# A change to a kernel

A Trainium2 kernel in raw Bass. Each change is traced through the code before it is run; then its result is given, and at the end why.

## The inputs

From the reference program:

~~~python
D_MODEL = 1024
BATCH = 1
SEQ = 512
DEPTH = 1
GRID_W = 64
CTX_LEN = 256
D_FF = 2816
MACARON_WEIGHT = 0.5
S5_WIDTH = 512
S5_GROUP = 16
S5_GROUPS = S5_WIDTH // S5_GROUP
S5_STATE = 64
GLA_HEADS = 4
GLA_DK = 64
GLA_DV = 128
GLA_KEY = GLA_HEADS * GLA_DK
GLA_VAL = GLA_HEADS * GLA_DV
GLA_GATE_RANK = 16
GLA_GATE_NORM = 16.0
GLA_CHUNK = 64
N_DIR = 2
N_BRANCH = 2
N_MOD = 9
RMS_EPS = 1e-6
D_IN = S5_WIDTH + 2 * GLA_KEY + 2 * GLA_VAL + N_DIR * GLA_GATE_RANK + N_BRANCH * D_MODEL
kernel_name = 'hybrid_s5_gla_macaron_dit_layer'
f32 = jnp.float32
~~~

The reference program's inputs, by name, type and shape:

~~~text
x: float32 [1, 512, 1024]
c: float32 [1, 1024]
ctx: float32 [1, 256, 1024]
c_ctx: float32 [1024]
ada_w: float32 [1, 1024, 9216]
ada_b: float32 [1, 9216]
ffn1_norm: float32 [1, 1024]
ffn1_w_gate: float32 [1, 1024, 2816]
ffn1_w_up: float32 [1, 1024, 2816]
ffn1_w_down: float32 [1, 2816, 1024]
mix_norm: float32 [1, 1024]
w_in: float32 [1, 1024, 4128]
s5_lambda_re: float32 [1, 2, 32, 64]
s5_lambda_im: float32 [1, 2, 32, 64]
s5_log_dt: float32 [1, 2, 32]
s5_b_re: float32 [1, 2, 32, 64, 16]
s5_b_im: float32 [1, 2, 32, 64, 16]
s5_c_re: float32 [1, 2, 32, 16, 64]
s5_c_im: float32 [1, 2, 32, 16, 64]
s5_d: float32 [1, 512]
s5_glu_w: float32 [1, 512, 512]
s5_glu_b: float32 [1, 512]
s5_out: float32 [1, 512, 1024]
gla_gate_up: float32 [1, 2, 16, 256]
gla_gate_b: float32 [1, 2, 256]
gla_norm: float32 [1, 512]
gla_out: float32 [1, 512, 1024]
w_o: float32 [1, 1024, 1024]
ffn2_norm: float32 [1, 1024]
ffn2_w_gate: float32 [1, 1024, 2816]
ffn2_w_up: float32 [1, 1024, 2816]
ffn2_w_down: float32 [1, 2816, 1024]
final_norm: float32 [1024]
~~~

## The kernel

This version passes the check below. Parts that the changes do not touch are left out, as marked.

~~~python
from contextlib import ExitStack
import math
import numpy as np
import concourse.bass as bass
from concourse import mybir
F32 = mybir.dt.float32
F32R = mybir.dt.float32r
I32 = mybir.dt.int32
ALU = mybir.AluOpType
ACT = mybir.ActivationFunctionType
AX = mybir.AxisListType
P = 128
D = 1024
KD = D // P
FF = 2816
NL, NC = 512, 256
NT = NL + NC
# ... lines 18 to 70 left out
PARTS1, FFN1_JOBS = _parts([(1, SEG, False, False), (NSEG - 1, SEG, True, False), (1, TAIL, False, True)])
PARTS2, SEG0_JOBS = _parts([(1, SEG, False, False)])
PAIRS = (FF // P - SEG) // 2
LAST_AHEAD = 6
LAST_ORDER = [("down", 0, e) for e in range(KD)] + [("down", 1, e) for e in range(LAST_AHEAD)] + [("sum", 0, 0)] +\
    [("down", 1, e) for e in range(LAST_AHEAD, KD)] + [("sum", 1, 0)]
# ... lines 77 to 83 stand in the diff
PRODUCTS = ("p1", "p7", "p6", "p4", "p5", "p2", "p3")
NPROD = len(PRODUCTS)
RAW_BLOCK = {"p1": (0, 0), "p4": (1, 1), "p2": (0, 1)}
SUMS = ("p7", "p5", "p6", "p3")
SUMS_FOR = {"p7": 1, "p6": 4, "p5": 4, "p3": 4}
BY_DVE = ("p6", "p5")
# ... lines 90 to 93 left out
ADA_START = 2
ADA_RING = 2
# ... lines 96 to 99 left out
def ada_added(g, k):
    return sum(KD * ada_vecs(q) for q in range(ADA_START, g)) + k * ada_vecs(g)
# ... lines 102 to 104 left out
def fold_width(g):
    return D if ada_vecs(g) == 2 else D // 2
def folds_made(g):
    return FOLDS * (g - ADA_START)
def is_folded(g):
    return ADA_START < g < ADA_MIX
STRIP = 32
# ... lines 112 to 114 left out
def ada_summed(nth):
    return ADA_START if nth == 0 else None if nth == 1 else ADA_START + nth - 1
# ... lines 117 to 144 left out
NADA = 9 * KD
# ... lines 146 to 236 left out
def build(nc, a, out):
# ... lines 238 to 245 left out
    def place(name, shape, dt, at=None):
        size = int(np.prod(shape[1:])) * 4
        off = top[0] if at is None else at
        t = nc.alloc_sbuf_tensor_at(name, shape, dt, offset=off)
        if at is None:
            top[0] += (size + 63) // 64 * 64
        assert off + size <= nc.sbuf_usable_end, (name, off + size)
        return t
    KB = 1024
# ... lines 255 to 260 left out
    h_hi = place("h_hi", [P, KD, NT], F32R)
# ... lines 262 to 267 left out
    mod = place("mod", [P, NADA, 2], F32)
    amul = place("amul", [P, 3, KD, 2], F32)
# ... lines 270 to 283 left out
    scratch_at = top[0]
# ... lines 285 to 289 left out
    fold_sb = place("fold_sb", [P, D], F32, at=fold_at)
# ... lines 291 to 293 left out
    ada_at = (nc.sbuf_usable_end - 4 * (ADA_RING + 2) * D) // 64 * 64
    ada_w = place("ada_w", [P, ADA_RING, D], F32, at=ada_at)
    ada_acc = place("ada_acc", [P, 2, D], F32, at=ada_at + 4 * ADA_RING * D)
    vecs = place("vecs", [P, P], F32, at=ada_at + 4 * ADA_RING * D)
    m = [scratch_at]
# ... lines 299 to 320 left out
    twice = place("twice", [P, P], F32, at=x_at + 18 * KB)
    m[0] += 2 * KB
# ... lines 323 to 328 left out
    kz = place("kz", [P, NL], F32, at=x_at + 2 * KB)
    qz = [place("qz0", [P, 2, NL], F32, at=x_at + 4 * KB), place("qz1", [P, 2, NL], F32, at=ut_at + 8 * KB)]
    ke = place("ke", [P, NT], F32, at=x_at + 8 * KB)
    ket = place("ket", [P, 6, P], F32, at=x_at + 11 * KB)
    at_sb = place("at_sb", [P, 2, 4, P], F32, at=x_at + 14 * KB)
    s_cur = place("s_cur", [P, 2, 2, DV], F32, at=x_at + 22 * KB)
    s_st = place("s_st", [P, 2, 8, DV], F32, at=ut_at)
    g_a = [place("g_a0", [P, NT], F32, at=stream_at), place("g_a1", [P, NT], F32, at=stream_at + 12 * KB)]
    g_b = place("g_b", [P, NT], F32, at=stream_at + 3 * KB)
    g_c = place("g_c", [P, NT], F32, at=stream_at + 6 * KB)
    g_d = place("g_d", [P, NT], F32, at=stream_at + 9 * KB)
    v_t = place("v_t", [P, 4, NT], F32, at=ut_at)
    gate_buf = place("gate_buf", [P, 2, NL], F32, at=v_at + 8 * KB)
    stream2 = [place(f"stream2_{b}", [P, 3, 4, P], F32, at=o)
               for b, o in enumerate((u_at + 8 * KB, *(o_at + 6 * KB * n for n in range(Y_BUFFERS - 1))))]
# ... lines 344 to 350 left out
    y_hi = place("y_hi", [P, 4, NL], F32R, at=xs_at + 8 * KB)
    y_lo = place("y_lo", [P, 4, NL], F32R, at=xs_at + 16 * KB)
# ... lines 353 to 355 left out
    mb = place("mb", [P, KD, NL], F32, at=h_at + 16 * KB)
    yb_hi = place("yb_hi", [P, 4, NL], F32R, at=h_at + 32 * KB)
    yb_lo = place("yb_lo", [P, 4, NL], F32R, at=h_at + 40 * KB)
    gate_a = place("gate_a", [P, KD, NL], F32, at=scratch_at)
    m_hi = place("m_hi", [P, KD, NL], F32R, at=scratch_at)
    m_lo = place("m_lo", [P, KD, NL], F32R, at=v_at + 8 * KB)
    x_in = place("x_in", [P, 6, D], F32, at=h_at)
    quarter_at = ((h_at + 32 * KB, h_at + 40 * KB), (scratch_at + 32 * KB, scratch_at + 24 * KB), (ada_at, h_at + 40 * KB))
    ada_q = [[place(f"ada_q{b}_{g}", [P, KD, QW], F32, at=quarter_at[b][g]) for g in range(2)] for b in range(3)]
    squares = place("squares", [P, 6, D], F32, at=scratch_at)
    scaled = place("scaled", [P, KD, NT], F32, at=scratch_at)
    ada_row = place("ada_row", [P, 2, 2 * QW], F32, at=ada_at + 4 * ADA_RING * D)
    cs_wide = place("cs_wide", [P, KD, STRIP], F32, at=ada_at + 4 * ADA_RING * D + 4 * KB)
    def quarter_tile(g, q):
        return ada_q[q if q < 3 else 1][g]
    s5p = [s5_at]
    def prep(name, shape):
        t = place(name, shape, F32, at=s5p[0])
        s5p[0] += (int(np.prod(shape[1:])) * 4 + 63) // 64 * 64
        assert s5p[0] <= ada_at, name
        return t
    bm = prep("bm", [P, NDIR, 8, GC])
# ... lines 378 to 395 left out
    assert scratch_at + 40 * KB <= s5_at + 4 * KB
    lam_in = place("lam_in", [DG, 2, P], F32, at=s5t_at + 4 * KB)
    out_sb = place("out_sb", [P, 4, D], F32, at=h_at)
    xg = place("xg", [P, KD, NL], F32, at=h_at + 16 * KB)
    st_at = s5_at + 2 * NT * 4
    tx_hi = place("tx_hi", [P, 2, HK, HT], F32R, at=st_at)
    tx_lo = place("tx_lo", [P, 2, HK, HT], F32R, at=st_at + 8 * KB)
    part_sb = place("part_sb", [P, 2, 3, HT], F32, at=st_at + 16 * KB)
    assert st_at + 22 * KB <= ada_at
    wsum = place("wsum", [P, 2, 2, HK * P], F32, at=ada_at)
    def t_hi(i):
        return h_hi[:, HK * i:HK * i + HK, NL:NT] if i < 2 else tx_hi[:, i - 2, :, :]
# ... lines 408 to 491 left out
    with ExitStack() as es:
# ... lines 493 to 503 left out
        ada_here = [sem(f"ada_here{s}") for s in range(ADA_RING)]
# ... lines 505 to 507 left out
        acc_ok = sem("acc_ok")
# ... lines 509 to 553 left out
        xn_ok = sem("xn_ok")
        h_hi_ok = sem("h_hi_ok")
        h_ok = sem("h_ok")
# ... lines 557 to 644 left out
        def ada_src(g, k):
            return a["ada_w"][0][P * k:P * k + P, g * D:g * D + D]
        def ada_slot_free(g, k):
            before = KD * g + k - ADA_RING
            return ada_added(before // KD, before % KD + 1)
        @block.sync
        def _(sp):
# ... lines 652 to 657 left out
            def ada_tile(g, k, first=False):
                s = k % ADA_RING
# ... lines 660 to 667 left out
            def first_unit(v):
                sp.dma_start(raw(v, KD, P), first_src[v % 2][:, :, P * (v // 2):P * (v // 2) + P]).then_inc(w_here[v], 16)
            ada_cols_src = a["ada_w"][0].rearrange("(k p) c -> p k c", p=P)
            def quarter(q):
                for g in (1, 0):
# ... lines 673 to 680 stand in the diff
            quarter(2)
            sp.wait_ge(row_made, 3)
            quarter(3)
            def s5_batch(i):
                sp.wait_ge(s5_in_used, i + 1)
# ... lines 686 to 694 left out
            def ffn(first, pre, parts, with_ada):
# ... lines 696 to 698 left out
                def seg(part, i):
# ... lines 700 to 705 left out
                    for v in range(2 * tiles):
# ... lines 707 to 712 left out
                        if with_ada and part.segs + i == 0:
                            if v == 3:
                                sp.wait_ge(row_made, 4)
                            for k in ((), (), (), (0, 1), (), (2, 3), (4,), (5, 6))[v]:
                                ada_tile(ADA_START, k, k < ADA_RING)
# ... lines 718 to 720 left out
                    for v in range(part.downs):
                        if part.segs + i == 0:
                            for k in ((7,) if with_ada else (), () if with_ada else (5, 6), () if with_ada else (7,), ())[v]:
                                ada_tile(ADA_START if with_ada else ADA_MIX + 1, k)
# ... lines 725 to 742 left out
            def y_matrices(n):
# ... lines 744 to 747 left out
                for g in range(4):
                    lags = bass.AP(k_scr.tensor, (b * P + STRIP * g) * 15 * GC, [[GC, CH], [15 * GC, GC], [1, P]])
# ... lines 750 to 761 left out
            sp.wait_ge(xn_ok, 2 * KD)
# ... lines 763 to 823 left out
            for q in range(8):
                n = UNIT["wo"] + q
                unit(n, w_o[:, :, P * q:P * q + P], raw(n % 4, KD, P))
                for k in ((0,), (1,), (), (), (2,), (3,), (4,), (5, 6, 7))[q]:
                    ada_tile(ADA_MIX, k, k < ADA_RING)
# ... lines 829 to 859 left out
        def _(pool):
            pool.sem_inc(w_split, 4)
# ... lines 862 to 886 left out
                pool.tensor_scalar(side[:, 1, :, :], src, 1.0, 1.0, ALU.mult, ALU.mult)
                pool.wait_ge(hi_made, n + 1)
                pool.tensor_tensor(side[:, 0, :, :], src, hi.bitcast(F32), ALU.subtract).then_inc(w_split, 1)
            def ffn(units, jobs, parts_, fresh):
                def seg(part, i):
                    js = Seg(jobs + part.jobs, part.tiles, part.side)
# ... lines 893 to 900 stand in the diff
                                user = JOB["wo_b"] + v
                            pool.wait_ge(job_done, i * part.jseg + (user + 1))
                        parts(n % 4, part.tiles * P * part.per_down if v >= 2 * part.tiles else 1024, i * part.useg + (n + 1))
                for part in parts_:
                    for i in range(part.reps):
                        seg(part, i)
            ffn(UNIT["ffn1"], JOB["ffn1"], PARTS1, True)
            n = UNIT["q0"]
            while n < UNIT["ffn2"]:
                if n == UNIT["k"]:
                    pool.wait_ge(h_ok, KD + 3)
# ... lines 912 to 942 left out
        def _(pe):
# ... lines 944 to 975 left out
            def keep_busy(n):
                for _ in range(n):
                    pe.matmul(ctx_(JOB["ffn1"])[:, 0:P], ident[:, :], ident[:, :], start=True, stop=True)
            def row_products(q, g):
# ... lines 980 to 983 left out
                for k in range(KD):
                    r = STRIP * (k % 4)
                    last = pe.matmul(lat(j)[r:r + STRIP, QW * g:QW * g + QW], cs_wide[:, k, :], quarter_tile(g, q)[:, k, :],
# ... lines 987 to 989 left out
            def turn_rows(q, groups=(1, 0)):
                j = JOB["open"]
                pe.wait_ge(row_ok, q + 2 - (q == 0 and groups == (1,)))
                for g in groups:
                    for c in range(2):
                        at = 8 * q + 4 * g + 2 * c
                        last = pe.matmul(ctx_(j)[:, at:at + 2], ada_row[:, q % 2, QW * g + P * c:QW * g + P * c + P], strip_eye[:, 0:2],
# ... lines 997 to 1017 left out
                turn_x(t)
            turn_vecs()
            for t in range(4, 6):
                turn_x(t)
            turn_lambda()
# ... lines 1023 to 1039 stand in the diff
                if v % 2 == 0:
                    if v == 0:
                        pe.wait_ge(s5_in, i * (16 * 14) + 16 * 14)
                        for d in range(NDIR):
                            for q in range(2):
                                c = (2 * d + q) * P
# ... lines 1046 to 1049 left out
                else:
                    lag0 = h % 2
                    for g in range(4):
                        last = pe.matmul(lat(j)[STRIP * g:STRIP * g + GC, 0:P], bb[:, h % 2, 4 * (h // 2) + g, :],
# ... lines 1054 to 1114 left out
            def first_jobs(units, jobs):
                def part_hi(v, k, c):
                    wh, wl = wv((units + v) % 4, KD, P)
                    for r, st in enumerate((wl, wh)):
                        pe.matmul(lat(jobs + v)[:, c], st[:, k, :], h_hi[:, k, c], start=(k == 0 and r == 0), stop=False)
# ... lines 1120 to 1124 left out
                for h, c in enumerate(HALF):
                    rounded = (h_hi_ok, 2 * KD) if h == 0 else (hb_hi_ok, 0)
                    ready = (h_ok, 2 * KD) if h == 0 else (hb_ok, 0)
# ... lines 1128 to 1146 left out
            def ffn(units, jobs, parts, n, norms, act_base):
                two = n == NT
                def seg(part, i):
# ... lines 1150 to 1156 left out
                    def joint_hi(v, k):
                        pe.wait_ge(h_hi_ok, KD * norms + k + 1)
                        wh, wl = wv((u0 + v) % 4, KD, P)
                        for r, st in enumerate((wl, wh)):
                            for q in range(2):
                                pe.matmul((lat, ctx_)[q](js.gu(v))[:, 0:384], st[:, k, :],
                                          h_hi[:, k, 384 * q:384 * q + 384], start=(k == 0 and r == 0), stop=False)
                    def joint_lo(v, k):
                        pe.wait_ge(h_ok, KD * norms + k + 1)
                        wh = wv((u0 + v) % 4, KD, P)[0]
                        for q in range(2):
                            last = pe.matmul((lat, ctx_)[q](js.gu(v))[:, 0:384], wh[:, k, :],
                                             h_lo[:, k, 384 * q:384 * q + 384], start=False, stop=(k == KD - 1))
                        if k == KD - 1:
                            last.then_inc(job_done, 1)
# ... lines 1172 to 1174 left out
                    def joint_step(vs, k):
                        for v in vs:
                            joint_hi(v, k)
                        for v in vs:
                            joint_lo(v, k)
# ... lines 1180 to 1187 stand in the diff
                        joint_step((2,), 0)
                        turn_rows(1)
                        joint_step((2,), 1)
                        joint_step((0,), 2)
                        row_products(2, 1)
                        row_products(2, 0)
                        joint_step((1,), 2)
                        turn_rows(2)
                        joint_step((2,), 2)
                        joint_step((0, 1, 2), 3)
                        row_products(3, 1)
                        row_products(3, 0)
                        joint_step((0,), 4)
                        turn_rows(3)
                        joint_step((1, 2), 4)
                        joint_step((0, 1, 2), 5)
                        joint_step((0, 1, 2), 6)
                        joint_step((0, 1, 2), 7)
                    for v in range(joint, 2 * tiles):
# ... lines 1207 to 1217 left out
                        for k in range(KD):
                            if v == 0 and part.segs == 0:
                                terms.append((h_ok, KD * norms + k + 1))
                            if two:
                                mv = [(h_hi[:, k, 384 * q:384 * q + 384], h_lo[:, k, 384 * q:384 * q + 384],
                                       (lat, ctx_)[q](j)[:, 0:384]) for q in range(2)]
                            else:
                                mv = [(h_hi[:, k, 0:NL], h_lo[:, k, 0:NL], lat(j))]
                            terms.append((wh[:, k, :], wl[:, k, :], mv))
                        if two and nth == 0 and v == 2 * tiles - 1:
                            def sums_between(k, r):
                                n = 3 * (k - 2) + r
                                if n == 0:
                                    slot_free(js.down(2))
                                    pe.wait_ge(acc_ok, ada_added(ADA_START, KD))
                                if 0 <= n < 2 * KD:
                                    ada_sum(ada_ctx_cols(js.gu(v - 1)), ADA_START, n)
# ... lines 1235 to 1317 left out
            def tall_terms(name, q, j, toks, c=P):
# ... lines 1319 to 1321 left out
                for k in range(KD):
                    mv = [(h_hi[:, k, 0:NL], h_lo[:, k, 0:NL], lat(j)[0:c, :])]
                    if toks == NT:
                        mv.append((h_hi[:, k, NL:NT], h_lo[:, k, NL:NT], ctx_(j)[0:c, 0:NC]))
# ... lines 1326 to 1331 left out
            def input_part(p):
# ... lines 1333 to 1338 left out
                split_mm([(wh[:, k, :], wl[:, k, :], [(h_hi[:, k, c], h_lo[:, k, c], lat(j)[:, 0:c.stop - c.start])])
                          for k in range(KD)]).then_inc(job_done, 1)
            def latents(name, q, j, c, k0, k1):
                wh, wl = wv((UNIT[name] + q) % 4, KD, c)
                for k in range(k0, k1):
                    for r, (st, h) in enumerate(((wl, h_hi), (wh, h_lo), (wh, h_hi))):
# ... lines 1345 to 1347 left out
            def contexts(name, q, j, c, k0, k1):
                wh, wl = wv((UNIT[name] + q) % 4, KD, c)
                for k in range(k0, k1):
                    pe.wait_ge(hc_ok, k + 1)
                    for r, (st, h) in enumerate(((wl, h_hi), (wh, h_lo), (wh, h_hi))):
# ... lines 1353 to 1358 left out
            def low_rank_hi(k, o, c):
                side = wv(UNIT["glr"] % 4, KD, 4 * RANK)[1]
                pe.matmul(o, side[:, k, :], h_hi[:, k, c], start=(k == 0), stop=(k == KD - 1), skip_group_check=True)
# ... lines 1362 to 1365 left out
            for k in range(KD):
                pe.wait_ge(h_hi_ok, KD + k + 1)
# ... lines 1368 to 1377 left out
                pe.wait_ge(h_ok, KD + k + 1)
# ... lines 1379 to 1728 left out
        def _(act):
            own = [0]
            def link(ins):
                own[0] += 1
                ins.then_inc(act_own, 1)
                act.wait_ge(act_own, own[0])
# ... lines 1735 to 1758 left out
            act.activation(root[:, :], root[:, :], ACT.Sqrt, bias=eps[:, :], scale=1.0 / D).then_inc(root_ok, 1)
            j = JOB["vec"]
            is_done(act, j)
            act.activation(vt[:, :], lat(j)[:, 0:P], ACT.Copy).then_inc(slot_read[j % 4], 2)
            was_read(act, j)
            for v, row in enumerate((104, 112)):
                ins = act.activation(cs_wide[:, :, v], vt[:, row:row + 8], ACT.Silu)
            ins.then_inc(cond_ok, 1)
            for v, row in enumerate((104, 112)):
                ins = act.activation(cs[:, :, v], vt[:, row:row + 8], ACT.Silu)
            ins.then_inc(cond_ok, 1)
            def s5_trig():
# ... lines 1771 to 1774 left out
                act.activation(s5t[:, 11, :], s5t[:, 10, :], ACT.Sin, bias=halfpi[:, :], scale=-1.0).then_inc(s5_act, 1)
            act.wait_ge(small_in, 16 * SMALL)
            act.activation(s5t[:, 1, :], s5t[:, 0, :], ACT.Exp).then_inc(s5_act, 1)
            for q in range(QUARTERS):
                for g in (1, 0) if q == 0 else (0,):
                    act.wait_ge(row_made, q + 2 - g)
                    if q >= 2:
                        act.wait_ge(cols_made, q)
                    c = slice(QW * g, QW * g + QW) if q == 0 else slice(0, 2 * QW)
# ... lines 1784 to 1790 stand in the diff
                act.wait_ge(b_out, i * 64 + 16 * (f + 1))
                if f == 0:
                    cv = ctx_(j).rearrange("p (d q c) -> p d q c", d=NDIR, q=2)
                    for o, q, sg in ((cm, 0, nsgn), (cms, 1, sgn)):
                        act.activation(o[:, :, :, :].rearrange("p d g c -> p d (g c)"), cv[:, :, q, :], ACT.Copy,
                                       scale=sg[:, 0:1])
                act.activation(bt_sb[:, :, :].rearrange("p g c -> p (g c)"), lat(j), ACT.Copy)\
# ... lines 1798 to 1809 left out
            def last_root(h):
                j = last_job("sum", h)
                is_done(act, j)
                act.activation(root[:, 2 * h:2 * h + 2], ps[:, last_bank("sum", h), 0:2], ACT.Sqrt, bias=eps[:, :], scale=1.0 / D)\
                    .then_inc(slot_read[j % 4], 1)
            def ada_tile(g, k):
                s = k % ADA_RING
                act.wait_ge(acc_ok, ada_slot_free(g, k))
                act.dma_start(ada_w[:, s, :], ada_src(g, k)).then_inc(ada_here[s], 16)
            def fold_copies(g):
                act.wait_ge(acc_ok, ada_added(g, KD))
                if g > ADA_START + 1:
                    act.wait_ge(folded, folds_made(g - 1))
                t, w = ada_vec(g, 0), fold_width(g)
                other = ada_vec(g, 1) if ada_vecs(g) == 2 else t[:, w:D]
                act.activation(fold_sb[0:64, 0:w], t[64:P, 0:w], ACT.Copy)
                act.activation(fold_sb[64:P, 0:w], other[0:64, 0:w], ACT.Copy).then_inc(fold_copied, 1)
            def fold_copies_again(g):
                act.wait_ge(folded, folds_made(g) - 1)
                t, w = ada_vec(g, 0), fold_width(g) // 2
                for r in (0, 64):
                    act.activation(fold_sb[r:r + 32, 0:w], t[r + 32:r + 64, 0:w], ACT.Copy)
                    last = act.activation(fold_sb[r + 32:r + 64, 0:w], t[r:r + 32, w:2 * w], ACT.Copy)
                last.then_inc(fold_copied, 1)
            def ffn(jobs, parts, n, act_base, blocks_of_h=None, tile_hi=None):
                def seg(part, i):
                    js = Seg(jobs + part.jobs, part.tiles, part.side)
                    g = ADA_START + part.segs + i
                    for f in range(part.tiles):
# ... lines 1839 to 1844 left out
                        if n == NT and ADA_START < g < ADA_MIX:
# ... lines 1846 to 1857 left out
                        if by_banks(part, f):
                            act.wait_ge(gu_half_ok, 1)
                            act.activation(*(t[:, 0, :] for t in (dst, src)), ACT.Copy).then_inc(act_half_ok, 1)
                            dst, src = (t[:, 1, :] for t in (dst, src))
                        act.wait_ge(gu_ok, i * SEG + (act_base + part.segs * SEG + f + 1))
                        act.activation(dst, src, ACT.Copy).then_inc(act_hi_ok, 1)
# ... lines 1864 to 1869 left out
                    if n == NT and ADA_START < g < ADA_MIX:
# ... lines 1871 to 1876 left out
            for g in range(4):
                act.dma_start(dg5[STRIP * g:STRIP * g + GC, :], a["s5_d"][0].rearrange("(b g c) -> g c b", g=4, c=GC)[g],
# ... lines 1879 to 1888 left out
            act.activation(root[:, 0:4], rows_lat(), ACT.Sqrt, bias=eps[:, :], scale=1.0 / D).then_inc(root_lat, 1)
# ... lines 1890 to 1897 left out
            for k in range(KD):
                act.wait_ge(xn_ok, KD + k + 1)
                act.activation(h_hi[:, k, 0:NL], gu[:, k % 2, 0:NL], ACT.Identity, bias=mod[:, 24 + k, 0:1])\
                    .then_inc(h_hi_ok, 1)
# ... lines 1902 to 1906 left out
            act.activation(root[:, 4:6], rows_ctx(), ACT.Sqrt, bias=eps[:, :], scale=1.0 / D).then_inc(root_ctx, 1)
# ... lines 1908 to 1911 left out
            def evac_tokens(j, dst, n, rows, scale=1.0):
                is_done(act, j)
                ins = act.activation(w_major(dst[:, 0:NL]), row_major(lat(j)[0:rows, :]), ACT.Copy, scale=scale)
                if n == NT:
                    ins = act.activation(dst[:, NL:NT], ctx_(j)[0:rows, 0:NC], ACT.Copy)
                ins.then_inc(slot_read[j % 4], 1)
            for q in range(2):
                evac_tokens(JOB[f"q{q}"], qt[:, q, :], NL, P, DK ** -0.5)
            for k in range(KD):
                act.wait_ge(xnc_ok, k + 1)
                act.activation(h_hi[:, k, NL:NT], gu[:, k % 2, NL:NT], ACT.Identity, bias=mod[:, 24 + k, 1:2])\
# ... lines 1923 to 1927 left out
            act.activation(w_major(glr[0:64, 0:384]), src[:, :, 0:48], ACT.Copy)
            act.activation(w_major(glr[64:P, 0:P]), src[:, :, 48:64], ACT.Copy)
            act.activation(glr[64:P, P:384], ctx_(j)[0:64, 0:NC], ACT.Copy).then_inc(slot_read[j % 4], 1)
            for q in range(2):
                evac_tokens(JOB["k"] + q, kt[:, q, :], NT, P)
            def softplus(p):
# ... lines 1934 to 1937 left out
                act.activation(g[:, :].rearrange("p (b c) -> p b c", b=2), both(GJ["z", p], 384), ACT.Abs,
                               bias=vt[:, 124 + 2 * (p % 2) + p // 2:125 + 2 * (p % 2) + p // 2]).then_inc(z_abs, 1)
                act.wait_ge(z_abs, p + 1)
                link(act.activation(g[:, :], g[:, :], ACT.Exp, scale=-1.0))
                act.activation(g[:, :], g[:, :], ACT.Ln, bias=ones[:, 0:1]).then_inc(z_a, 1)
            def decays(p):
                act.wait_ge(z_d, p + 1)
                gv = g_c[:, :].rearrange("p (c t) -> p c t", t=LC)
                act.activation(g_a[p % 2][:, 0:NL], g_b[:, 0:NL], ACT.Exp, scale=1.0 / 16)
                link(act.activation(decay[:, p % 2, :], gv[:, :, (LC - 1 if p % 2 == 0 else 0)], ACT.Exp, scale=1.0 / 16))
                act.activation(g_b[:, 0:NL], g_b[:, 0:NL], ACT.Exp, scale=-1.0 / 16)
                act.activation(g_d[:, :], g_d[:, :], ACT.Exp, scale=1.0 / 16)
                act.activation(g_c[:, 0:NL], g_c[:, 0:NL], ACT.Exp, scale=1.0 / 16).then_inc(e_a, 1)
            def take_v(t):
                j = JOB["vt"] + t
                is_done(act, j)
                act.activation(v_sb[:, t, :], lat(j), ACT.Copy).then_inc(slot_read[j % 4], 1)
            def take_keys(p):
                j = GJ["ket", p]
                is_done(act, j)
                act.activation(ket[:, 0:4, :].rearrange("p t c -> p (t c)"), lat(j), ACT.Copy)
                act.activation(ket[:, 4:6, :].rearrange("p t c -> p (t c)"), ctx_(j)[:, 0:2 * P], ACT.Copy)\
                    .then_inc(slot_read[j % 4], 1)
            def take_u(p):
# ... lines 1962 to 1965 left out
                act.activation(u_t[:, q, :, c], by_place[:, ::-1, :], ACT.Copy).then_inc(slot_read[j % 4], 1)
            def take_out(p, parts=range(4)):
                for t in parts:
                    j = GJ["out", p] + t
                    is_done(act, j)
                    act.activation(o_sb[:, t, DV * (p - 1):DV * (p - 1) + 2 * DV].rearrange("p (b c) -> p b c", b=2),
                                   both(j, DV), ACT.Copy)\
                        .then_inc(slot_read[j % 4], 1)
                    was_read(act, j)
                    act.sem_inc(o_ok, 1)
# ... lines 1976 to 2006 left out
            act.activation(r_sb[:, 0, :], lat(GJ["r", 0]), ACT.Copy).then_inc(slot_read[GJ["r", 0] % 4], 1)
# ... lines 2008 to 2026 left out
            for name, b, j in CHUNK_JOBS:
# ... lines 2028 to 2032 left out
                elif name == "r":
                    act.activation(r_sb[:, R_ORDER[b], :], lat(j), ACT.Silu).then_inc(slot_read[j % 4], 1)
                    if b == 3:
                        act.wait_ge(o_rs, 1)
                        act.activation(oms[:, :], oms[:, :], ACT.Sqrt, bias=eps[:, :], scale=1.0 / DV).then_inc(o_rs, 1)
                else:
# ... lines 2039 to 2044 left out
                    act.activation(xs[:, 0:nctx, dgs], ctxs, ACT.Copy).then_inc(slot_read[j % 4], 1)
# ... lines 2046 to 2049 left out
            for c in range(4):
                was_read(act, CJ["ybt", c])
                act.activation(yb_hi[:, c, :], r_sb[:, c, :], ACT.Copy).then_inc(ybh_ok, 1)
# ... lines 2053 to 2058 left out
            for c in range(4):
# ... lines 2060 to 2064 left out
                act.activation(y32[:, c, :], turned(c), ACT.Copy).then_inc(yh_ok, 1)
            def gated(c):
                act.wait_ge(ya_ok, c + 1)
                act.activation(ya_hi[:, c, :], lat(MJ["glu", c]), ACT.Copy).then_inc(yah_ok, 1)
            for c in range(4):
                j = MJ["glu", c]
                is_done(act, j)
                act.activation(lat(j), lat(j), ACT.Sigmoid, bias=vt[:, 120 + c:121 + c]).then_inc(glu_sig, 1)
# ... lines 2073 to 2075 left out
            for t in range(KD):
                act.wait_ge(m32_ok, t + 1)
                act.activation(m_hi[:, t, :], lat(JOB["ma"] + t), ACT.Copy).then_inc(mh_ok, 1)
# ... lines 2079 to 2093 left out
            def hi_half(h, k):
                c = HALF[h]
                act.wait_ge((xn_ok, xnb_ok)[h], (2 * KD, 0)[h] + k + 1)
                act.activation(h_hi[:, k, c], xn_tile(k), ACT.Identity, bias=mod[:, 48 + k, 0:1])\
                    .then_inc((h_hi_ok, hb_hi_ok)[h], 1)
# ... lines 2099 to 2114 left out
            def copy_h(n):
                if n == 0:
                    act.wait_ge(hb_ok, KD)
                for b in range(2):
                    act.activation(odd_bank(1 - n, b), two(h_hi[:, HK * n:HK * n + HK, HT:2 * HT], b).bitcast(F32), ACT.Copy)                        .then_inc(h_copied, 1)
            def tile_hi(t):
                for b in range(2):
                    act.wait_ge(t_made, 2 * t + b + 1)
                    act.activation(two(t_hi(T_ORDER[t]), b), odd_bank(T_BANKS[t], b), ACT.Copy).then_inc(t_hi_ok, 1)
# ... lines 2124 to 2129 left out
            def copy_a21(q):
# ... lines 2131 to 2136 left out
                act.activation(ps[:, 3, :], raw_block(q, 1, 0), ACT.Copy).then_inc(a21_copied, 1)
# ... lines 2138 to 2141 left out
            def prepare(b):
# ... lines 2143 to 2146 left out
                if kind == "down":
                    raw_here(act, stage_unit("down", n) + i // 2)
                    act.activation(down_half(w_hi, b), raw_down(n, i), ACT.Copy).then_inc(block_hi, 1)
                else:
# ... lines 2151 to 2154 left out
                    act.activation(half_of(w_hi, b), block_source(n, i), ACT.Copy).then_inc(block_hi, 1)
            def group(q):
                m = q // 2
                def part(i, bank):
# ... lines 2159 to 2161 left out
                    act.activation(part_sb[:, q % 2, i, :], bank_of(q, bank), ACT.Copy).then_inc(part_ok, 1)
                def quarter(n):
                    t, h, src = quarters_of(q)[n]
                    c = slice(HT * h, HT * h + HT)
                    if q % 2 == 0:
                        if n < 3:
                            act.wait_ge(quarter_ok, 3 * q + n + 1)
                        else:
                            product_done(act, q, 6)
                        if n == 0 and m:
                            act.wait_ge(gated_ok, 4 * m)
                        act.activation(silu[:, t, c], src, ACT.Silu).then_inc(silu_ok, 1)
                    else:
                        act.wait_ge(gated_ok, 4 * m + n + 1)
                        act.activation(act_hi[:, 2 * (m % 2) + t, c], src, ACT.Copy).then_inc(gated_hi, 1)
# ... lines 2177 to 2198 left out
            for k in range(KD):
                last_square(0, k)
                act.activation(xg[:, k, HALF[0]], x[:, k, HALF[0]], ACT.Copy, scale=vt[:, 96 + k:97 + k]).then_inc(xg_ok, 1)
# ... lines 2202 to 2219 left out
        def _(dve):
            own = [0]
            def link(ins):
                own[0] += 1
                ins.then_inc(dve_own, 1)
                dve.wait_ge(dve_own, own[0])
            TT, TS, STT = dve.tensor_tensor, dve.tensor_scalar, dve.scalar_tensor_tensor
# ... lines 2227 to 2231 left out
            dve.memset(cs_wide[:, :, :], 0.0).then_inc(consts, 1)
# ... lines 2233 to 2238 left out
            dve.sem_inc(b_out, 16)
            dve.sem_inc(k_out, 16)
            for q in range(2):
                dve.sem_inc(c_out[q], 16)
            f = [s5t[:, q, :] for q in range(16)]
            dt, lr, li, th = f[1], f[2], f[3], f[6]
            def s5_lambda():
# ... lines 2246 to 2249 left out
                TS(lr, lam_cols(0), -1e-4, None, ALU.min).then_inc(slot_read[j % 4], 1)
            def s5_angle():
# ... lines 2252 to 2260 left out
                TS(th, f[6], PI_MAX, -PI_MAX, ALU.min, ALU.max).then_inc(s5_dve, 1)
# ... lines 2262 to 2265 left out
            def s5_roots():
                dve.wait_ge(s5_act, 4)
                dve.memset(pr[:, 0, :], 1.0)
                dve.memset(pis[:, 0, :], 0.0)
                TT(pr[:, 1, :], f[8], f[11], ALU.mult)
                link(TT(f[9], f[8], f[9], ALU.mult))
                link(TS(f[13], pr[:, 1, :], -1.0, None, ALU.add))
                link(TT(f[14], f[13], lr, ALU.mult))
                link(TT(f[15], f[9], li, ALU.mult))
                link(TT(f[14], f[14], f[15], ALU.add))
                TT(coef[:, 0, :], f[14], f[12], ALU.mult)
                link(TT(f[15], f[13], li, ALU.mult))
                link(TT(f[13], f[9], lr, ALU.mult))
                link(TT(f[15], f[13], f[15], ALU.subtract))
                link(TT(f[15], f[15], f[12], ALU.mult))
                TS(coef[:, 1, :], f[15], sgn[:, 0:1], None, ALU.mult)
                link(dve.tensor_copy(pis[:, 1, :], f[9]))
            def s5_powers():
                for n in (1, 2, 4):
                    re, im = pr[:, 1:n + 1, :], pis[:, 1:n + 1, :]
                    re_n, im_n = (w[:, n:n + 1, :].to_broadcast([P, n, DG]) for w in (pr, pis))
                    t = [s5t[:, 4 * q:4 * q + n, :] for q in range(4)]
                    TT(t[0], re, re_n, ALU.mult)
                    TT(t[1], im, im_n, ALU.mult)
                    TT(t[2], re, im_n, ALU.mult)
                    link(TT(t[3], im, re_n, ALU.mult))
                    TT(pr[:, n + 1:2 * n + 1, :], t[0], t[1], ALU.subtract)
                    link(TT(pis[:, n + 1:2 * n + 1, :], t[2], t[3], ALU.add))
                link(TS(pis[:, :, :], pis[:, :, :], sgn[:, 0:1], None, ALU.mult))
                dve.tensor_copy(lam8[:, 0, :], pr[:, 8, :])
                link(TS(lam8[:, 1, :], pis[:, 8, :], -1.0, None, ALU.mult))
            s5_n = [0]
            def s5_link(i, ins):
                s5_n[0] += 1
                ins.then_inc(s5_own, 1)
# ... lines 2301 to 2351 left out
            def ada_add(g, k):
                s = k % ADA_RING
                tile = ada_w[:, s, :]
                dve.wait_ge(ada_here[s], (g - ADA_START) * (16 * KD // ADA_RING) + 16 * (k // ADA_RING + 1))
                for v in range(ada_vecs(g)):
                    acc = ada_vec(g, v)
                    if k == 0:
                        TS(acc, tile, cs[:, k, v:v + 1], None, ALU.mult).then_inc(acc_ok, 1)
                    else:
                        dve.wait_ge(acc_ok, ada_added(g, k - 1) + v + 1)
                        STT(acc, tile, cs[:, k, v:v + 1], acc, ALU.mult, ALU.add).then_inc(acc_ok, 1)
# ... lines 2363 to 2407 left out
            def norm(q, n):
# ... lines 2409 to 2411 left out
                def xn(k):
                    if k >= 2:
                        dve.wait_ge(h_ok, KD * q + k - 1)
                    for c, v in parts:
                        ins = STT(gu[:, k % 2, c], x[:, k, c], amul[:, q, k, v:v + 1], rstd(j, c), ALU.mult, ALU.mult)
                    ins.then_inc(xn_ok, 1)
                    if k == KD - 1:
                        dve.wait_ge(xn_ok, KD * q + KD)
                        dve.sem_inc(slot_read[(j + 1) % 4], 1)
                dve.wait_ge(cols_ok, q + 1)
                xn(0)
                for k in range(KD):
                    if k + 1 < KD:
                        xn(k + 1)
                    dve.wait_ge(xn_ok, KD * q + k + 1)
                    dve.wait_ge(h_hi_ok, KD * q + k + 1)
                    for c, v in parts:
                        ins = STT(h_lo[:, k, c], gu[:, k % 2, c], mod[:, 24 * q + k, v:v + 1],
                                  h_hi[:, k, c].bitcast(F32), ALU.add, ALU.subtract)
                    ins.then_inc(h_ok, 1)
            def tiles_of_h(f_):
# ... lines 2433 to 2438 left out
                def add(bank, part, k, h, op=ALU.add, flip=False, last=False):
                    for b in range(2):
                        o, term = odd_bank(bank, b), h_part(part, k, h, b)
                        ins = TT(o, *((term, o) if flip else (o, term)), op)
                        if last:
                            ins.then_inc(t_made, 1)
# ... lines 2445 to 2547 left out
            def st_down(m):
                for e in range(KD):
                    j = down_job(m, e)
                    is_done(dve, j)
                    STT(x[:, e, 0:NL], ps[:, DOWN_BANKS[m][e], :], mod[:, 64 + e, 0:1], x[:, e, 0:NL], ALU.mult, ALU.add)\
# ... lines 2553 to 2558 left out
            def st_last():
                def token(h, e):
                    j = last_job("down", h, e)
                    is_done(dve, j)
                    STT(x[:, e, HALF[h]], ps[:, last_bank("down", h, e), HALF[h]], mod[:, 64 + e, 0:1], x[:, e, HALF[h]],
# ... lines 2564 to 2568 left out
                def scaled_out(t, b, nth):
                    dve.wait_ge(out_turned, nth)
                    TS(out_sb[:, t, 512 * b:512 * b + 512], ps[:, OUT_BANKS[t, b], :], root[:, t:t + 1], None, ALU.mult)\
# ... lines 2572 to 2602 left out
            def ffn(jobs, parts, n, q, act_base):
                def seg(part, i):
# ... lines 2605 to 2613 left out
                    ada_here_now = q == 0 and 0 < nth < ADA_MIX - ADA_START
                    for f_ in range(tiles):
                        jg, ju = js.gu(2 * f_), js.gu(2 * f_ + 1)
                        if part.side:
                            if f_ == 0:
                                read(js.side(0))
                                dve.sem_inc(s5_in_used, 1)
                            s5_c(i, f_)
                        read(jg)
                        done(ju)
                        hi, lo, sl, up = act_hi[:, f_, 0:n], act_lo[:, f_, 0:n], silu[:, f_ % 2, 0:n], lat(ju)
# ... lines 2625 to 2627 left out
                        if q == 0 and ada_summed(nth) and f_ == (0 if nth else tiles - 1):
# ... lines 2629 to 2632 left out
                        if q and nth == 0 and f_ == tiles - 1:
                            ada_bias(ada_late(ju), ADA_MIX + 1)
                        if by_banks(part, f_):
# ... lines 2636 to 2645 left out
                        dve.wait_ge(gu_ok, i * SEG + (a0 + f_ + 1))
                        dve.wait_ge(act_hi_ok, i * SEG + (a0 + f_ + 1))
                        TT(lo, up, hi.bitcast(F32), ALU.subtract).then_inc(act_lo_ok, 1)
                        dve.wait_ge(act_lo_ok, i * SEG + (a0 + f_ + 1))
                        dve.sem_inc(slot_read[ju % 4], 1)
                        if nth == 0 and q:
                            for k in range(*((0, 2), (4, 6), (7, 8), (8, 8))[f_]):
                                ada_add(ADA_MIX + 1, k)
                            tiles_of_h(f_)
                            for k in ((2, 3), (6,), (), ())[f_]:
                                ada_add(ADA_MIX + 1, k)
# ... lines 2657 to 2662 stand in the diff
                                s5_b(i, f_ + 1)
                            done(j)
                            s5_lags(i, f_, j, lambda: read(j))
                        if ada_here_now:
                            for e in ((0,), (1, 2), (3, 4), (5, 6))[f_]:
                                ada_add(ADA_START + nth, e)
# ... lines 2669 to 2673 left out
                    for k in range(KD):
# ... lines 2675 to 2679 left out
                        if n == NT:
                            for src, c, v in ((lat(j)[:, 0:384], slice(0, 384), 0), (ctx_(j)[:, 0:NL - 384], slice(384, NL), 0),
                                              (ctx_(j)[:, NL - 384:384], slice(NL, NT), 1)):
                                ins = STT(x[:, k, c], src, mod[:, g, v:v + 1], x[:, k, c], ALU.mult, ALU.add)
                        else:
                            ins = STT(x[:, k, 0:NL], lat(j), mod[:, g, 0:1], x[:, k, 0:NL], ALU.mult, ALU.add)
                        ins.then_inc(slot_read[j % 4], 1)
                        if ada_here_now and k == 3:
                            ada_add(ADA_START + nth, KD - 1)
                        if ada_here_now and k == 4:
                            fold(ADA_START + nth)
                        if ada_here_now and k == 5:
                            fold_again(ADA_START + nth)
# ... lines 2693 to 2705 left out
            def late_down(js):
                def token(k, c, v, j):
                    is_done(dve, j)
                    STT(x[:, k, c], lat(j)[:, 0:c.stop - c.start], mod[:, 16 + k, v:v + 1], x[:, k, c], ALU.mult, ALU.add)\
# ... lines 2710 to 2740 left out
            def mixer_scaled(k):
                if k >= 2:
                    dve.wait_ge(h_ok, KD + k - 1)
                STT(gu[:, k % 2, 0:NL], x[:, k, 0:NL], amul[:, 1, k, 0:1], rstd_lat(), ALU.mult, ALU.mult).then_inc(xn_ok, 1)
            def mixer_low(k):
                dve.wait_ge(xn_ok, KD + k + 1)
                dve.wait_ge(h_hi_ok, KD + k + 1)
                STT(h_lo[:, k, 0:NL], gu[:, k % 2, 0:NL], mod[:, 24 + k, 0:1], h_hi[:, k, 0:NL].bitcast(F32),
                    ALU.add, ALU.subtract).then_inc(h_ok, 1)
            def norm_mixer():
# ... lines 2751 to 2762 left out
                def xn_ctx(k):
                    if k >= 2:
                        dve.wait_ge(hc_ok, k - 1)
                    STT(gu[:, k % 2, c], x[:, k, c], amul[:, 1, k, 1:2], rstd_ctx(), ALU.mult, ALU.mult).then_inc(xnc_ok, 1)
                xn_ctx(0)
                for k in range(KD):
# ... lines 2769 to 2772 left out
                    STT(h_lo[:, k, c], gu[:, k % 2, c], mod[:, 24 + k, 1:2], h_hi[:, k, c].bitcast(F32),
                        ALU.add, ALU.subtract).then_inc(hc_ok, 1)
            def plain_tile(k, j):
                by_bank = [t[:, k, :].rearrange("p (b c) -> p b c", b=2) for t in (scaled, x)]
                return TT(by_bank[0], by_bank[1], both(j, 384), ALU.mult)
            def quarter_bias(q, g):
                at = slice(KD * g + 2 * q, KD * g + 2 * q + 2)
                link(TT(mod[:, at, :], open_cols(q, g), vt[:, at].unsqueeze(2).to_broadcast([P, 2, 2]), ALU.add))
            def quarter_scale(q):
                return STT(amul[:, 0, 2 * q:2 * q + 2, :], mod[:, KD + 2 * q:KD + 2 * q + 2, :], 1.0,
                           vt[:, 72 + 2 * q:74 + 2 * q].unsqueeze(2).to_broadcast([P, 2, 2]), ALU.add, ALU.mult)
            def quarter_mod(q):
                if q == 0:
                    dve.wait_ge(cols_made, 1)
                    quarter_bias(0, 1)
                    dve.sem_inc(cond_ok, 1)
# ... lines 2789 to 2795 left out
                    link(quarter_scale(q))
                else:
                    is_done(dve, JOB["open"])
                    quarter_bias(q, 1)
                    quarter_bias(q, 0)
# ... lines 2801 to 2813 stand in the diff
                is_done(dve, j)
                dve.tensor_copy(x[:, :, P * t:P * t + P], ps[:, 2 * (j % 4):2 * (j % 4) + 2, :].rearrange("p b (k c) -> p (b k) c", c=P))\
                    .then_inc(slot_read[j % 4], 2 if t == 4 else 1)
            dve.wait_ge(root_ok, 1)
            dve.reciprocal(root[:, :], root[:, :]).then_inc(root_inv, 1)
            for t in (0, 3, 4, 5):
# ... lines 2820 to 2823 left out
            for k in range(PLAIN):
# ... lines 2825 to 2827 left out
            quarter_low(0)
            for k in range(PLAIN, KD):
                last = plain_tile(k, j)
            last.then_inc(slot_read[j % 4], 1)
            s5_angle()
            quarter_mod(1)
# ... lines 2834 to 2846 stand in the diff
                ti, d = p // 2, p % 2
                j = GJ["z", p]
                gb_col = vt[:, 124 + 2 * d + ti:125 + 2 * d + ti]
                dve.wait_ge(z_abs, p + 1)
                link(TS(g_b[:, :].rearrange("p (b c) -> p b c", b=2), both(j, 384), gb_col, 0.0, ALU.add, ALU.min))
                dve.sem_inc(slot_read[j % 4], 1)
# ... lines 2853 to 2871 left out
            def masked(p):
# ... lines 2873 to 2877 left out
                for hp in range(2):
                    ins = dve.copy_predicated(at_sb[:, hp, :, :],
                                              tri[:, d, :].unsqueeze(1).to_broadcast([P, 4, P]).bitcast(I32),
                                              (lat, ctx_)[hp](j).rearrange("p (t c) -> p t c", t=4))
                link(ins)
                dve.sem_inc(slot_read[j % 4], 1)
            def states(p):
# ... lines 2885 to 2888 left out
                for half in range(2):
# ... lines 2890 to 2909 left out
                    dve.sem_inc(slot_read[j % 4], 1)
                dve.sem_inc(s_ok, 1)
# ... lines 2912 to 2915 left out
            link(TS(twice[:, :], ident[:, :], 1.0, None, ALU.add))
# ... lines 2917 to 3022 left out
            for c in range(4):
                dve.wait_ge(yh_ok, c + 1)
                TT(y_lo[:, c, :], turned(c), y_hi[:, c, :].bitcast(F32), ALU.subtract).then_inc(yl_ok, 1)
                if c % 2:
                    dve.wait_ge(yl_ok, c + 1)
                    dve.sem_inc(slot_read[MJ["yt", c // 2] % 4], 1)
# ... lines 3029 to 3045 left out
            def m_low(t):
# ... lines 3047 to 3050 left out
                dve.sem_inc(slot_read[j % 4], 1)
# ... lines 3052 to 3092 left out
            def xn_half(h, k):
# ... lines 3094 to 3098 left out
                STT(xn_tile(k), x[:, k, c], amul[:, 2, k, 0:1], rstd_half(h), ALU.mult, ALU.mult).then_inc(made, 1)
            def low_half(h, k):
# ... lines 3101 to 3103 left out
                STT(h_lo[:, k, c], xn_tile(k), mod[:, 48 + k, 0:1], h_hi[:, k, c].bitcast(F32),
                    ALU.add, ALU.subtract).then_inc((h_ok, hb_ok)[h], 1)
# ... lines 3106 to 3164 left out
~~~

## The check

Each version is built for the chip and then run in the instruction-level simulator with its race detector on. The run must end, and the outputs must be finite and agree with the reference within bounds. A version can fail by a data race, a semaphore race, a deadlock, NaN or inf, wrong values, a read of memory that it has not written, or a refusal by the build. The simulator fills memory that was never written with NaN and refuses most reads of bytes that still belong to an earlier tile.

## Change 1, to the kernel above

~~~diff
--- before.py
+++ after.py
@@ -77,7 +77,7 @@
 LAST_BANKS = (4, 6, 2, 0)
 FFN2_JOBS = SEG0_JOBS + KD * (PAIRS - 1) + len(LAST_ORDER)
 HT = NL // 2
-PLAIN = 5
+PLAIN = 3
 QUARTERS = 4
 QW = D // QUARTERS
 HK = KD // 2
@@ -673,8 +673,8 @@
                     c = g * D + q * QW
                     sp.dma_start(quarter_tile(g, q)[:, :, :], ada_cols_src[:, :, c:c + QW]).then_inc(ada_here0[g][q], 16)
             first_unit(0)
+            quarter(0)
             first_unit(1)
-            quarter(0)
             first_unit(2)
             quarter(1)
             sp.wait_ge(row_made, 2)
@@ -893,8 +893,6 @@
                     for v in range(part.useg):
                         n = units + part.units + v
                         pool.wait_ge(w_here[n % 4], i * (4 * part.useg) + 16 * (n // 4 + 1))
-                        if fresh and n == 2:
-                            pool.wait_ge(h_ok, 2)
                         if not fresh or n >= 4:
                             user = js.gu(v - 4) if v >= 4 else js.jobs - KD + 2 * v + 1
                             if not fresh and part.segs + i == 0 and v < 4:
@@ -1023,17 +1021,15 @@
             spread_roots()
             wait_read(pe, JOB["open"])
             wait_read(pe, JOB["ffn1"])
-            keep_busy(8)
             pe.wait_ge(cond_ok, 1)
             row_products(0, 1)
             keep_busy(3)
             turn_rows(0, (1,))
-            keep_busy(6)
             row_products(0, 0)
             keep_busy(2)
             pe.wait_ge(cond_ok, 3)
             turn_rows(0, (0,))
-            keep_busy(8)
+            keep_busy(5)
             def s5_side(i, v, j):
                 h = v // 2
                 pe.wait_ge(bp_ok, i * 8 + (v + 1))
@@ -1180,8 +1176,12 @@
                     if joint:
                         joint_start(0)
                         joint_start(1)
-                        joint_step((0, 1), 0)
-                        joint_step((0, 1), 1)
+                        for k in range(2):
+                            for v in range(2):
+                                joint_hi(v, k)
+                        for k in range(2):
+                            for v in range(2):
+                                joint_lo(v, k)
                         row_products(1, 1)
                         row_products(1, 0)
                         joint_start(2)
@@ -1784,7 +1784,9 @@
                     act.activation(ada_row[:, q % 2, c], lat(JOB["open"])[:, c], ACT.Copy).then_inc(row_ok, 1)
                 for k in (2 * q, 2 * q + 1):
                     act.wait_ge(xn_ok, k + 1)
-                    act.activation(h_hi[:, k, :], scaled[:, k, :], ACT.Copy).then_inc(h_hi_ok, 1)
+                    for t, v in ((slice(0, NL), 0), (slice(NL, NT), 1)):
+                        ins = act.activation(h_hi[:, k, t], scaled[:, k, t], ACT.Identity, scale=amul[:, 0, k, v:v + 1], bias=mod[:, k, v:v + 1])
+                    ins.then_inc(h_hi_ok, 1)
                 if q == 1:
                     s5_trig()
             def s5_side(i, f, j):
@@ -2657,6 +2659,10 @@
                         if q == 0 and part.segs == 0:
                             for k in ((2, 3, 4), (5, 6), (7,), ())[f_]:
                                 ada_add(ADA_START, k)
+                            if f_ == 2:
+                                s5_roots()
+                            if f_ == 3:
+                                s5_powers()
                         if part.side:
                             j = js.side(2 * f_ + 1)
                             if f_ + 1 < SEG:
@@ -2801,13 +2807,13 @@
                     dve.sem_inc(slot_read[JOB["open"] % 4], 1)
                     quarter_scale(q).then_inc(cols_ok, 1)
                     dve.wait_ge(cols_ok, 1)
-                for k in (2 * q, 2 * q + 1):
-                    for t, v in ((slice(0, NL), 0), (slice(NL, NT), 1)):
-                        last = TS(scaled[:, k, t], scaled[:, k, t], amul[:, 0, k, v:v + 1], mod[:, k, v:v + 1], ALU.mult, ALU.add)
-                    last.then_inc(xn_ok, 1)
+                dve.sem_inc(xn_ok, 2)
             def quarter_low(q):
                 for k in (2 * q, 2 * q + 1):
                     dve.wait_ge(h_hi_ok, k + 1)
+                    for t, v in ((slice(0, NL), 0), (slice(NL, NT), 1)):
+                        last = TS(scaled[:, k, t], scaled[:, k, t], amul[:, 0, k, v:v + 1], mod[:, k, v:v + 1], ALU.mult, ALU.add)
+                    link(last)
                     TT(h_lo[:, k, :], scaled[:, k, :], h_hi[:, k, :].bitcast(F32), ALU.subtract).then_inc(h_ok, 1)
             for t in range(6):
                 j = x_job(t)
@@ -2834,13 +2840,11 @@
             quarter_low(1)
             quarter_mod(2)
             quarter_low(2)
-            s5_roots()
+            ada_add(ADA_START, 0)
             quarter_mod(3)
             quarter_low(3)
             dve.sem_inc(s5_in_used, 1)
-            for k in range(2):
-                ada_add(ADA_START, k)
-            s5_powers()
+            ada_add(ADA_START, 1)
             ffn(JOB["ffn1"], PARTS1, NT, 0, 0)
             norm_mixer()
             def take_logits(p):
~~~

### Trace

1. The hunks in order.
- H1: `PLAIN` goes from 5 to 3; it splits the `plain_tile(k, j)` writes of `scaled[:, k, :]` around `quarter_low(0)`.
- H2: on SP, `quarter(0)` is issued before `first_unit(1)`; semaphores `ada_here0`, `w_here`.
- H3: Pool loses `pool.wait_ge(h_ok, 2)` at unit 2.
- H4: PE loses two `keep_busy` runs and shortens a third; bank `ctx_(JOB["ffn1"])`.
- H5: `joint_hi` for k = 0, 1 runs before any `joint_lo`; `h_hi_ok`, `h_ok`.
- H6: ScalarE forms `h_hi` with Identity and reads `scaled`, `amul`, `mod`.
- H7: `s5_roots` and `s5_powers` move into the first FFN segment at f_ = 2, 3; `s5t`, `pr`, `pis`, `coef`, `lam8`.
- H8: the `TS` on `scaled` moves from `quarter_mod` to `quarter_low`; `xn_ok` rises by `dve.sem_inc(xn_ok, 2)`.
- H9: `ada_add(ADA_START, 0)` moves ahead of `quarter_mod(3)`; `ada_here`, `acc_ok`, `ada_acc`.

2. H8 and H6, counts. Four quarters add 2 each, so `xn_ok` ends at 8 = KD as before. ScalarE waits for k + 1, that is 1, 2 in quarter 0 and 7, 8 in quarter 3. The odd targets are crossed by the same single increment as the even ones. `h_hi_ok` and `h_ok` still rise once per k, up to 8.

3. Does the bare `sem_inc` stand for finished data? The Trainium skill, PSUM — Partial Sum Buffer, warns that a sequencer-side increment can fire once earlier instructions are dispatched, before they complete. So each write needs a completed wait ahead of it.
- `mod`: `quarter_bias` is wrapped in `link`, which waits on `dve_own`.
- `amul`: `link(quarter_scale(q))` in one branch, and `quarter_scale(q).then_inc(cols_ok, 1)` with `dve.wait_ge(cols_ok, 1)` in the last.
- `scaled`: tiles 3..7 come from `for k in range(PLAIN, KD)`, before `quarter_mod(1)`. Tiles 0..2 come from `range(PLAIN)`, ahead of `quarter_low(0)`. Every quarter has a linked instruction after those tiles and before its increment. The same page calls the VectorE queue strict FIFO, and `link` is what this kernel relies on for completion.
The exact place of `quarter_mod(0)` is in lines left out (2820 to 2827). Its old `TS` read `scaled[:, 0:2]`, so it follows those two tiles.

4. H1. Quarter 0 needs k = 0, 1, both below 3. Quarter 1 needs k = 2, 3: tile 2 is from the first loop and tile 3 from the second, both before `quarter_mod(1)`. No tile is read unwritten.

5. H8, in-place write. `quarter_low` overwrites `scaled[:, k, t]` after `dve.wait_ge(h_hi_ok, k + 1)`. That increment rides on the second of ScalarE's two activations for k, so both reads lie before the write. `link(last)` orders the `TS` before the `TT`. `h_lo` is the VectorE value minus `h_hi`, so any rounding gap from ScalarE's fused multiply-add is absorbed into `h_lo`. Identity with pointer scale and bias on SBUF fp32 operands of shape [128, 1] is what the Trainium skill, ScalarE: Activation LUTs, describes as allowed.

6. H5. `joint_hi(v, 0)` needs `h_hi_ok` 1 and `joint_hi(v, 1)` needs 2. Both depend only on `xn_ok` ≥ 2, which does not wait on PE beyond `turn_rows(0, ...)`. `joint_lo` needs `h_ok` 1, 2 from `quarter_low(0)`. The `start=(k == 0 and r == 0)` matmul stays first in each bank, and v = 0, 1 use different job banks. The sums are only reordered.

7. H2, H3, H4. Each transfer in H2 keeps its own semaphore and targets, so only the order changes. The removed H3 wait guarded unit 2's split. The split's outputs sit in lines left out. The printed regions tied to `h_ok` 2 are `h_lo` and `scaled`, and no printed Pool line touches them; the rest cannot be checked. H4 removes matmuls without waits or increments; the waits on `cond_ok` 1 and 3 stay.

8. H9, overlap. `ada_add(2, 0)` writes `ada_vec(2, v)`, which lies in `ada_acc` at `ada_at + 8192`, 8 KiB long. `ada_row` occupies the first 4 KiB of it and `cs_wide` 1 KiB at +4 KiB. Is the write ordered after the last readers?
- The gate is `dve.wait_ge(ada_here[0], 16)`. SP issues tile k = 0 at v = 3 after `sp.wait_ge(row_made, 4)`.
- ScalarE's wait `row_made ≥ q + 2 - g` gives 1, 2 for q = 0, then 3, 4, 5 for q = 1, 2, 3. SP's `wait_ge(row_made, 3)` before `quarter(3)`, which reuses `ada_q[1]`, agrees: 3 means quarter 1 is done. So 4 means quarter 2 is done, which frees `ada_q[2][0]` at `ada_at` for `ada_w`.
- Quarter 3 is therefore not covered. VectorE at that point has passed `quarter_low(2)`, which follows `turn_rows(2)` and `h_hi_ok` 6.

9. Following quarter 3. PE runs `joint_step((2,), 2)` and `joint_step((0, 1, 2), 3)`, needing `h_ok` 3, 4, then `row_products(3, 1)` and `row_products(3, 0)`, which read `cs_wide[:, k, :]`. ScalarE then writes `ada_row[:, 1, c]`, bytes 2 KiB to 4 KiB of the region, and `turn_rows(3)` reads it. The old order put both `ada_add` calls after `is_done(dve, JOB["open"])` in `quarter_mod(3)`, which follows `turn_rows(3)`. The new order drops that edge for k = 0. The `TS` writes a full D-wide accumulator, since `tile` is `ada_w[:, s, :]`. One vector at +0 covers `ada_row`; one at +4 KiB covers `cs_wide`. `ada_vec` is left out, but either half of `ada_acc` collides. Neither PE's `row_products(3, ...)` nor ScalarE's copy (waits `row_made` 5, `cols_made` 3) waits on anything VectorE does after the `TS`.

10. Could the DMA gate close it after all? Lines 707 to 712 precede the `row_made` 4 wait and are left out. Unit 3 is the first use of its slot, and the printed wait for 4 would be idle if a later event already held SP. On the printed lines the write to `ada_acc` is unordered against quarter 3's use of `cs_wide` and `ada_row`. No cycle arises: `row_made` 4 needs nothing from `quarter_mod(3)`.

11. H7. `s5_roots` waits on `s5_act` 4, long since reached after `s5_trig`. `s5_b` and `s5_c` come later on the same queue, after the final `link` in `s5_powers`. `s5t` is placed in lines left out, so an overlap with FFN buffers cannot be tested.

12. Weighing. The counts, banks and operands of H1 to H6 and H8 hold on the printed lines. H9 leaves a VectorE write over `ada_row` and `cs_wide` with no order against PE and ScalarE in quarter 3. It is met before H7 and holds on every schedule as a missing edge. The race detector is expected to report the conflict.

Verdict before the run: it fails with a data race (chance of passing: 10 in 100).

### Result

The version failed with a data race.

~~~text
RaceCondition: Single-core race (core 0)
WRITE(ada_acc_82) without proper synchronization with prior op READ(cs_wide_147) which is PE instruction #209, but this WRITE is only synchronized with PE instructions through #176.
Prior Instruction I-2037 :  PE Matmult wait:S[ada_first0_or_gate0_3]>=16 out=[dt.float32@ps_set+3072:[[4096, 32], [1, 256]]] in=[dt.float32@ada_q1_0_140_set:[[2048, 128], [1, 256]], dt.float32@cs_wide_147_set:[[256, 128], [1, 32]]] start_tensor_calc=True stop_tensor_calc=False tile_size=(128, 32) tile_position=(0, 0) 
Current Instruction I-12914 : DVE TensorScalarPtr out=[dt.float32@ada_acc_82_set+1024:[[2048, 128], [1, 1024]]] in=[dt.float32@ada_w_81_set:[[2048, 128], [1, 1024]], dt.float32@cs_60_set+1:[[16, 128], [1, 1]]] op0=AluOpType.mult reverse0=False op1=AluOpType.bypass reverse1=False apply_transpose=False is_tensor_scalar_addr=False is_scalar_tensor_tensor=False is_tensor_tensor_scan=False negate_second_output=False  update:S[acc_ok]++1
~~~

## Trying a fix

Step 9 found it: the message's `ada_acc_82` write at +1024 elements is the second `TS` of `ada_add(ADA_START, 0)`. It covers `cs_wide_147`, read by PE #209 on `ada_q1_0`, quarter 3; PE is ordered only through #176. The write must follow `quarter_mod(3)`.

~~~diff
--- before.py
+++ after.py
@@ -2841,6 +2841,6 @@
             quarter_mod(2)
             quarter_low(2)
+            quarter_mod(3)
             ada_add(ADA_START, 0)
-            quarter_mod(3)
             quarter_low(3)
             dve.sem_inc(s5_in_used, 1)
~~~

`quarter_mod(3)` waits for `JOB["open"]`, which `turn_rows(3)` completes after every read of `cs_wide` and `ada_row`, so both accumulator writes become ordered. The tile's arrival cannot hang on `quarter_low(3)`: in the failed run VectorE reached this write before `quarter_mod(3)`. The remaining risk is a fault hidden behind this one, in the late `s5_roots` and `s5_powers` or in left-out readers of their results; it is judged moderate. Chance of passing: 82 in 100.

The patched version passed the check.

The pass confirms that `ada_add(ADA_START, 0)` after `quarter_mod(3)` is ordered in the simulator; no chip ran it. That the `is_done` branch serves quarter 3 rested on left-out lines.

The patch cures the fault. It gives up starting this add before quarter 3 is finished, but keeps it ahead of `quarter_low(3)`. The other hunks passed together; none was tested alone.

## Why change 1 failed

The rule comes from the code: `ada_acc` shares bytes with `ada_row` and `cs_wide`, so a write there needs a semaphore path from their last readers. Before the change, both adds followed `quarter_mod(3)`, whose wait on `JOB["open"]` likely covered all of quarter 3.

A chip would be exposed too (not run): the Trainium skill, Trainium Architecture — The Big Picture, says engines synchronize only through semaphores, so the matmuls could read accumulator values as weights.

The trace in hindsight. Steps 8 and 9 decided it, and both hold: the gate at `row_made` 4 ends at quarter 2, and `ada_acc` overlies `cs_wide`.

Step 9 left open where `ada_vec` lies; the message places the second vector at +1024 elements, over `cs_wide`. Step 10 could not exclude a later gate in the left-out SP lines; the message shows none that covers the reported read.

The overlap of the first vector with `ada_row` was not reported separately; in the patched version that write also follows `quarter_mod(3)`. Steps 7 and 11 rested on left-out lines; their hunks passed the simulator in the patched version.

To carry over. When a write is moved earlier on its engine, list every `place(...)` name, with or without `at=`, over its destination bytes and check that a wait still ahead of it follows the last earlier reads and writes of each on other engines. Count the gating semaphore up to the final loop trip.
